# A change to a kernel

A Trainium2 kernel in Tile. Each change is traced through the code before it is run; then its result is given, and at the end why.

## The inputs

From the reference program:

~~~python
D_MODEL = 1024
BATCH = 1
SEQ = 512
DEPTH = 1
PLE_DIM = 256
CONV_WIDTH = 1024
CONV_K = 3
N_HEADS = 4
QK_DIM = 1024
V_DIM = 2048
DK = QK_DIM // N_HEADS
DV = V_DIM // N_HEADS
CHUNK = 64
EPS = 1e-6
SPLIT_SIZES = (CONV_WIDTH, CONV_WIDTH, CONV_WIDTH, CONV_WIDTH,
               QK_DIM, QK_DIM, V_DIM, V_DIM, V_DIM, N_HEADS, N_HEADS,
               D_MODEL, D_MODEL)
N_IN = sum(SPLIT_SIZES)
SPLIT_POINTS = tuple(int(s) for s in np.cumsum(SPLIT_SIZES)[:-1])
kernel_name = "hybrid_shortconv_mlstm_gated_merge"
_drawn_inputs = setup_inputs
def setup_inputs(seed: int = 0) -> dict:
    key = jax.random.key(seed)
    ks = jax.random.split(key, 16)
    nrm = jax.random.normal
    f32 = jnp.float32
    x = nrm(ks[0], (BATCH, SEQ, D_MODEL), f32)
    p = nrm(ks[1], (DEPTH, BATCH, SEQ, PLE_DIM), f32)
    g_mix = 1.0 + 0.02 * nrm(ks[2], (DEPTH, D_MODEL), f32)
    w_in = nrm(ks[3], (DEPTH, D_MODEL, N_IN), f32) * D_MODEL ** -0.5
    conv_w = nrm(ks[4], (DEPTH, CONV_K, CONV_WIDTH), f32) * CONV_K ** -0.5
    conv_b = 0.02 * nrm(ks[5], (DEPTH, CONV_WIDTH), f32)
    w_a_out = nrm(ks[6], (DEPTH, CONV_WIDTH, D_MODEL), f32) * CONV_WIDTH ** -0.5
    gb_noise = 0.1 * nrm(ks[7], (DEPTH, 2 * N_HEADS), f32)
    f_offset = jnp.concatenate([jnp.zeros((N_HEADS,), f32), jnp.linspace(3.0, 6.0, N_HEADS, dtype=f32)])
    b_gates = gb_noise + f_offset
    g_head = 1.0 + 0.02 * nrm(ks[8], (DEPTH, V_DIM), f32)
    w_b_out = nrm(ks[9], (DEPTH, V_DIM, D_MODEL), f32) * V_DIM ** -0.5
    w_o = nrm(ks[10], (DEPTH, D_MODEL, D_MODEL), f32) * D_MODEL ** -0.5
    g_ple = 1.0 + 0.02 * nrm(ks[11], (DEPTH, D_MODEL), f32)
    w_ple_gate = nrm(ks[12], (DEPTH, D_MODEL, D_MODEL), f32) * D_MODEL ** -0.5
    w_ple = nrm(ks[13], (DEPTH, PLE_DIM, D_MODEL), f32) * PLE_DIM ** -0.5
    g_final = 1.0 + 0.02 * nrm(ks[14], (D_MODEL,), f32)
    return {"x": x, "p": p, "g_mix": g_mix, "w_in": w_in, "conv_w": conv_w,
            "conv_b": conv_b, "w_a_out": w_a_out, "b_gates": b_gates,
            "g_head": g_head, "w_b_out": w_b_out, "w_o": w_o, "g_ple": g_ple,
            "w_ple_gate": w_ple_gate, "w_ple": w_ple, "g_final": g_final}
def setup_inputs(seed=0):
    import zlib
    import numpy as np
    out = dict(_drawn_inputs(seed))
    spreads = {}
    factors = {'g_mix': 4.185,
     'conv_b': 44.696,
     'g_head': 64.0,
     'g_ple': 64.0,
     'g_final': 8.251,
     'p': 8.0,
     'w_ple_gate': 8.0,
     'w_ple': 8.0}
    for name, (base, spread) in spreads.items():
        noise = np.random.default_rng([zlib.crc32(name.encode()), seed]).standard_normal(out[name].shape)
        drawn = base * np.exp(spread * noise) if base else spread * noise
        out[name] = __import__('jax').numpy.asarray(drawn.astype(out[name].dtype))
    for name, factor in factors.items():
        out[name] = (out[name] * factor).astype(out[name].dtype)
    return out
~~~

## The kernel

This version passes the check below. Parts that the changes do not touch are left out, as marked.

~~~python
from collections import deque
from contextlib import ExitStack
import concourse.bass as bass
import concourse.tile as tile
from concourse import mybir
from concourse.masks import make_identity
from concourse._compat import with_exitstack
F32 = mybir.dt.float32
F32R = mybir.dt.float32r
AF = mybir.ActivationFunctionType
ALU = mybir.AluOpType
P = 128
S = 512
NT = S // P
D = 1024
KT = D // P
PLE = 256
NH = 4
DK = 256
DV = 512
EPS = 1e-6
NEG = -1e30
XA, BA, CA, ZA = 0, 1024, 2048, 3072
Q, K, V, O, ZB = 4096, 5120, 6144, 8192, 10240
IG, GA, GB = 12288, 12296, 13320
HC = 4
HH = HC // 2
CW = 512
NRAW = 4
@with_exitstack
def hybrid_block(ctx, tc, x, p, g_mix, w_in, conv_w, conv_b, w_a_out, b_gates, g_head,
# ... lines 32 to 34 left out
    ET = mybir.EngineType
    ctx.enter_context(tc.manual_schedule(engines={ET.PE, ET.Activation, ET.DVE, ET.Pool}))
    const = ctx.enter_context(tc.tile_pool(name="const", bufs=1))
    wraw = ctx.enter_context(tc.tile_pool(name="wraw", bufs=NRAW))
    wsplit = ctx.enter_context(tc.tile_pool(name="wsplit", bufs=2))
    ps_mm = ctx.enter_context(tc.tile_pool(name="ps_mm", bufs=4, space=bass.MemoryType.PSUM))
    ps_x = ctx.enter_context(tc.tile_pool(name="ps_x", bufs=4, space=bass.MemoryType.PSUM))
    dram = ctx.enter_context(tc.tile_pool(name="dram", bufs=1, space=bass.MemoryType.DRAM))
    def open_pool(name, bufs=1, **kw):
        c = tc.tile_pool(name=name, bufs=bufs, reuse_waits="tile", **kw)
        return c, c.__enter__()
    def close(*cs):
        for c in cs:
            c.__exit__(None, None, None)
# ... lines 49 to 55 left out
    H2 = S // 2
    def chunk(view, k0, pieces):
        got, pos = [], 0
        for c, n in pieces:
            got.append((view[:, k0:k0 + HC, c:c + n], slice(0, HC), slice(pos, pos + n)))
            pos += n
        chunks.append(got)
        return len(chunks) - 1
    def block(view, pieces, halves=(0, HC)):
        for k0 in halves:
            operands.append((chunk(view, k0, pieces), []))
    def pair(view, p1, p2, on_dve=0):
        where = ((p1, 0), (p1, HC), (p2, HC), (p2, 0)) if on_dve == 2 else ((p1, 0), (p1, HC), (p2, 0), (p2, HC))
        b11, b21, b12, b22 = (chunk(view, k, p) for p, k in where)
        if on_dve == 2:
            b12, b22 = b22, b12
        e2, e3 = (dve if on_dve >= n else None for n in (2, 1))
        t3 = [(b12, b22, e3)]
        operands.extend([(b11, [(b11, b12, None)]), (b21, [] if e3 else t3), (b11, [(b11, b22, e2)]),
                         (b22, t3 if e3 else []), (b11, [(b11, b21, e2)]), (b12, []), (b11, [])])
# ... lines 76 to 94 left out
    spare = {b12[0]: None}
# ... lines 96 to 110 left out
        for to, c, eng in add:
# ... lines 112 to 115 left out
    raws, splits, pieces, active, fresh = {}, {}, deque(), [], []
    def load_raw(between=None):
        i = state["raw"]
        state["raw"] += 1
        raws[i] = spare[i] if i in spare else wraw.tile([P, HC, CW], F32, name=f"wraw{i}", tag="wraw")
        for src, ks, cs in chunks[i]:
            nc.sync.dma_start(raws[i][:, ks, cs], src)
            if between:
                between = between()
        if i in begun:
            active.append(begin_sum(i))
    def add_chunk(to, c, ks):
        for src, _, cs in chunks[c]:
            nc.gpsimd.dma_start(raws[to][:, ks, cs], src[:, ks, :], accum_op=ALU.add)
    def begin_sum(i):
        yield
        yield
        for h in range(2):
            add_chunk(i, begun[i], slice(HH * h, HH * h + HH))
    def load_free():
        while state["raw"] < len(chunks):
            i = state["raw"]
            if (spare[i] is None) if i in spare else (sum(c not in spare for c in raws) >= NRAW):
                break
            load_raw()
    def split_tiles(i, h):
        parts = [wsplit.tile([P, HH, CW], F32R, name=f"w{u}{i}{h}", tag=f"w{u}{h}", align_bytes=256)
                 for u in ("hi", "lo")]
        splits.setdefault(i, []).append(parts)
        return raws[operands[i][0]][:, HH * h:HH * h + HH, :], *parts
    def split_half(i, h, e_lo=None):
        t, hi, lo = split_tiles(i, h)
        act.activation(hi, t, AF.Copy)
        (e_lo or dve).tensor_tensor(lo, t, hi.bitcast(F32), ALU.subtract)
        ks = slice(HH * h, HH * h + HH)
        for to, c, eng in operands[i][1]:
            if eng is not None:
                eng.tensor_tensor(raws[to][:, ks, :], raws[to][:, ks, :], raws[c][:, ks, :], ALU.add)
            else:
                add_chunk(to, c, ks)
        if h == 1:
            done(i)
    def done(i):
        for c in [c for c in raws if last_use[c] == i]:
            del raws[c]
        load_free()
    def queue_split():
        i = state["split"]
        if i < len(operands):
            state["split"] = i + 1
            pieces.extend((i, h) for h in range(2))
    def next_operand(follow=True):
        i = state["use"]
        state["use"] += 1
        while pieces:
            split_half(*pieces.popleft())
        if follow:
            queue_split()
        got = splits.pop(i)
        return [[got[kt // HH][u][:, kt % HH, :] for kt in range(HC)] for u in range(2)]
    def tick():
        new = [g for g in fresh if not next(g, True)]
        fresh.clear()
        if pieces:
            split_half(*pieces.popleft())
        active[:] = [g for g in active if not next(g, True)] + new
    def step(*some):
        tick()
        fresh.extend(g for g in some if g is not None)
    def drain():
        while active or fresh:
            tick()
    def mm3(ps, a, b, first, last, **kw):
        pe.matmul(ps, lhsT=a[0], rhs=b[0], start=first, stop=False, **kw)
        pe.matmul(ps, lhsT=a[0], rhs=b[1], start=False, stop=False, **kw)
        pe.matmul(ps, lhsT=a[1], rhs=b[0], start=False, stop=last, **kw)
    def cut(hi, lo, src, scale=None):
        if scale is None:
            act.activation(hi, src, AF.Copy)
            dve.tensor_tensor(lo, src, hi.bitcast(F32), ALU.subtract)
        else:
            act.activation(hi, src, AF.Copy, scale=scale)
            dve.scalar_tensor_tensor(lo, src, scale, hi.bitcast(F32), ALU.mult, ALU.subtract)
    def newton(e, a, r):
        dve.tensor_tensor(e, a, r, ALU.mult)
        dve.tensor_tensor(e, e, r, ALU.mult)
        dve.tensor_scalar(e, e, -0.5, 1.5, ALU.mult, ALU.add)
    ident = const.tile([P, P], F32, name="ident")
    make_identity(nc, ident)
    cmask = const.tile([P, P], F32, name="cmask")
# ... lines 206 to 208 left out
    mhalf = const.tile([P, NT], F32, name="mhalf")
    pool.memset(mhalf, -0.5)
    ones = const.tile([P, 1], F32, name="ones")
    dve.memset(ones, 1.0)
    ple_d = dram.tile([P, NT, D], F32, name="ple_d")
    mx_d = dram.tile([NH, S], F32, name="mx_d")
    yt_d = [dram.tile([P, 2, HC, H2], F32, name=f"yt_d{h}") for h in range(NH)]
    qk_d = {h: dram.tile([P, 4, S], F32, name=f"qk_d{h}") for h in (1, 3)}
    sg_d = [dram.tile([P, NT, CW], F32, name=f"sg_d{g}") for g in range(4)]
    z_d = {h: dram.tile([P, NT, DV], F32, name=f"z_d{h}") for h in (1, 3)}
    hn_ctx, hnp = open_pool("hn", side="right")
    hn_hi = hnp.tile([P, KT, S], F32R, name="hn_hi", align_bytes=256)
    hn_lo = hnp.tile([P, KT, S], F32R, name="hn_lo", align_bytes=256)
    hn = (hn_hi, hn_lo)
    hs_ctx, hsp = open_pool("hs", side="right")
    hs = {i: [hsp.tile([P, HC, H2], F32R, name=f"hs{i}{u}", align_bytes=256) for u in range(2)] for i in (1, 0, 3, 2)}
    tp_ctx, tp = open_pool("temps")
    def temp(tag, name=None, dt=F32):
        return tp.tile([P, S], dt, name=name or tag, tag=tag, bufs={"c": 3}.get(tag, 2))
    order = ["ma", "mb"]
    def bank(m, tag=None):
        return ps_mm.tile([P, S], F32, name="mm", tag=tag or order[m // 2], bufs=2)
    def block_fm(post=None):
        pss = [None] * 4
        for c in range(2):
            w = next_operand()
            for m in range(4):
                if c == 0:
                    pss[m] = bank(m)
                for kt in range(HC):
                    mm3(pss[m], [u[kt][:, m * P:(m + 1) * P] for u in w], [u[:, c * HC + kt, :] for u in hn],
                        c == 0 and kt == 0, c == 1 and kt == HC - 1)
                step(post(m, pss[m]) if c == 1 else None)
    def block_tm(lhs, post):
        pss = [None] * NT
        for c, (parts, k0) in enumerate(lhs):
            w = next_operand()
            for t in range(NT):
                if c == 0:
                    pss[t] = bank(t)
                for kt in range(HC):
                    mm3(pss[t], [u[:, k0 + kt, t * P:(t + 1) * P] for u in parts], [u[kt] for u in w],
                        c == 0 and kt == 0, c == len(lhs) - 1 and kt == HC - 1)
                step(post(t, pss[t]) if c == len(lhs) - 1 else None)
    def strassen(lhs, sink, fm=False, groups=1, place=None, at_once=False):
        acc, bb, cc, sn, sv = ([None, None] for _ in range(5))
        def product(j, banks, tag, task):
            for g in range(groups):
                w = next_operand()
                x = lhs[j * groups + g]
                for i in range(2):
                    if tag and g == 0:
                        banks[i] = bank(i, tag)
                    for f in (range(2) if fm else (0,)):
                        for kt in range(HC):
                            if fm:
                                f0 = (2 * i + f) * P
                                o, a, b = banks[i][:, f * H2:(f + 1) * H2], [u[kt][:, f0:f0 + P] for u in w], [u[:, kt, :] for u in x]
                            else:
                                o, a, b = banks[i], [u[:, kt, i * P:(i + 1) * P] for u in x], [u[kt] for u in w]
                            mm3(o, a, b, bool(tag) and g == 0 and kt == 0 and f == 0, g == groups - 1 and kt == HC - 1,
                                skip_group_check=not tag or f > 0)
                    step(task(i) if g == groups - 1 else None)
        def snap(to, i, tag, src, scale):
            to[i] = temp(tag)
            act.activation(to[i], src, AF.Copy, scale=scale)
        def out(u, v, op, n, t):
            c = place(n, t) if place else temp("c")
            dve.tensor_tensor(c, u, v, op)
            return c
        def t1(i):
            snap(sn, i, "s", acc[i], 1.0)
            yield
        def t2(i):
            c = out(sn[i], bb[i], ALU.add, 0, i)
            yield
            yield from sink(0, i, c)
        def t3(i):
            snap(sv, i, "v", cc[i], 1.0)
            yield
        def t5(i):
            snap(sn, i, "s", acc[i], -1.0)
            c = out(sn[i], cc[i], ALU.subtract, 1, i)
            yield
            yield from sink(1, i, c)
        def t6(i):
            snap(sn, i, "s", acc[i], -1.0)
            c = out(sn[i], sv[i], ALU.subtract, 1, 2 + i)
            if not at_once:
                yield
            yield from sink(1, 2 + i, c)
        a, b = order
        product(0, acc, a, t1)
        product(1, bb, b, t2)
        product(2, cc, b, t3)
        product(3, cc, None, lambda i: None)
        product(4, acc, None, t5)
        product(5, acc, None, t6)
        product(6, acc, None, lambda i: sink(0, 2 + i, acc[i]))
        order.reverse()
    def sink_conv(c, u, v, ya, ct):
# ... lines 310 to 312 left out
        held = {}
        def taps(f):
            to = v[:, part[f]]
            dve.tensor_scalar(to, u[:, f, 2:], w[f][2], None, ALU.mult)
            for j in range(2):
                dve.scalar_tensor_tensor(to, u[:, f, j:j + H2], w[f][j], to, ALU.mult, ALU.add)
        def put(src, h):
            if not ya:
                ya.extend(hp.tile([P, KT, S], F32R, name=f"ya{i}", tag=t, align_bytes=256) for i, t in enumerate(("qk", "vv")))
            to = [t[:, c:c + 2, h * H2:(h + 1) * H2] for t in ya]
            src = src.rearrange("p (f s) -> p f s", f=2)
            act.activation(to[0], src, AF.Copy)
            yield
            dve.tensor_tensor(to[1], src, to[0].bitcast(F32), ALU.subtract)
        def split(t):
            return t.rearrange("p (f s) -> p f s", f=2)
        def first(i, src):
            if i == 0:
                held["x"] = src
                return
            dve.memset(u[:, :, :2], 0.0)
            dve.tensor_tensor(u[:, :, 2:], split(held["x"]), split(src), ALU.mult)
            for f in range(2):
                yield
                taps(f)
        def second(i, src):
            if i == 0:
                for f in range(2):
                    dve.scalar_tensor_tensor(v[:, part[f]], v[:, part[f]], b[f], src[:, part[f]], ALU.add, ALU.mult)
                return
            z = temp("e", "cz")
            act.activation(z, src, AF.Sigmoid)
            dve.tensor_tensor(v, v, src, ALU.mult)
            yield
            dve.tensor_tensor(v, v, z, ALU.mult)
            yield
            yield from put(v, 0)
        def third(i, src):
            if i == 0:
                held["b"] = src
                return
            z = temp("e", "cz")
            act.activation(z, src, AF.Sigmoid)
            g = held["g"] = ct[0]
            dve.tensor_tensor(g, held["b"], src, ALU.mult)
            yield
            dve.tensor_tensor(g, g, z, ALU.mult)
# ... lines 360 to 376 left out
        def sink(n, t, src):
            yield from ((first, fourth), (second, third))[n][t // 2](t % 2, src)
        return sink
    start_ctx, sp = open_pool("start")
    pin = sp.tile([P, NT, PLE], F32, name="pin", tag="hsf0", align_bytes=256)
# ... lines 382 to 385 left out
    raws[0] = wraw.tile([P, HC, CW], F32, name="wraw0", tag="wraw")
    def load_ple(n):
        for src, ks, cs in chunks[0][2 * n:2 * n + 2]:
            nc.sync.dma_start(raws[0][:, ks, cs], src)
# ... lines 390 to 392 left out
    def keep_warm(n):
        for _ in range(n):
            pe.matmul(warm, lhsT=hn_lo[:, 0, :P], rhs=hn_lo[:, 0, :], start=True, stop=True)
    keep_warm(6)
    pT = [sp.tile([P, 2, S], F32R, name=f"pT{i}", tag="pT" if i else "hsf1", align_bytes=256) for i in range(2)]
    wg = sp.tile([P, KT, P], F32R, name="wg", align_bytes=256)
    prow = sp.tile([64, P], F32, name="prow")
    wg_raw = sp.tile([P, KT, 2 * NH], F32, name="wg_raw")
    bg = sp.tile([NH, 2], F32, name="bg")
    ss = sp.tile([P, NT], F32, name="ss")
    tmp = [sp.tile([P, NT], F32, name=f"rtmp{i}") for i in range(3)]
    ples = [temp(u, f"ple{i}") for i, u in enumerate("cccessvv")]
    xin = sp.tile([P, NT, D], F32, name="xin", tag="xin")
    hnf = sp.tile([P, KT, S], F32, name="hnf")
# ... lines 407 to 421 left out
    prm = const.tile([P, 64], F32, name="prm")
# ... lines 423 to 428 left out
    def turn_p(k):
        pt = bank(k)
        for t in range(NT):
            pe.transpose(pt[:, t * P:(t + 1) * P], pin[:, t, k * P:(k + 1) * P], ident)
        return pt
    def square_x(t):
        act.activation(sq, xin[:, t, :], AF.Square, accum_out=ss[:, t:t + 1])
    def power_x(t):
        dve.tensor_scalar(tmp[0][:, t:t + 1], ss[:, t:t + 1], 1.0 / D, EPS, ALU.mult, ALU.add)
        pool.tensor_tensor(tmp[1][:, t:t + 1], tmp[0][:, t:t + 1], mhalf[:, :1], ALU.pow)
    def scale_x(t):
        a, r, e = (u[:, t:t + 1] for u in tmp)
        dve.scalar_tensor_tensor(e, r, a, r, ALU.mult, ALU.mult)
        dve.tensor_scalar(e, e, -0.5, 1.5, ALU.mult, ALU.add)
        dve.tensor_scalar(xin[:, t, :], xin[:, t, :], r, e, ALU.mult, ALU.mult)
    def turn_x(k):
        pt = ps_x.tile([P, S], F32, name="pt", tag="x")
        for t in range(NT):
            pe.transpose(pt[:, t * P:(t + 1) * P], xin[:, t, k * P:(k + 1) * P], ident)
        cut(hn_hi[:, k, :], hn_lo[:, k, :], pt, gm[:, k:k + 1])
    def join_x(k):
        dve.tensor_tensor(hnf[:, k:k + 2, :], hn_hi[:, k:k + 2, :].bitcast(F32), hn_lo[:, k:k + 2, :].bitcast(F32), ALU.add)
    def keep_ple(t, n, ps, on_dve=False):
        u = ples[4 * n + t]
        if on_dve:
            dve.tensor_copy(u, ps)
        else:
            act.activation(u, ps, AF.Copy)
    for h in range(2):
        split_tiles(0, h)
    def split_quarter(q, e_lo):
        hi, lo = (u[:, q % HH, :] for u in splits[0][q // HH])
        raw = raws[0][:, q, :]
        act.activation(hi, raw, AF.Copy)
        e_lo.tensor_tensor(lo, raw, hi.bitcast(F32), ALU.subtract)
    def quarter(q):
        hi, lo = (u[:, q % HH, :] for u in splits[0][q // HH])
        return hi, lo, raws[0][:, q, :]
    def low(hi, lo, src):
        dve.tensor_tensor(lo, src, hi.bitcast(F32), ALU.subtract)
    ptp = turn_p(0)
    dve.tensor_copy(pT[0][:, 0, :], ptp)
    hi, lo, raw = quarter(0)
    act.activation(hi, raw, AF.Copy)
    low(pT[0][:, 0, :], pT[1][:, 0, :], ptp)
    low(hi, lo, raw)
# ... lines 475 to 486 left out
    def ple_part(ps, n, k, t):
        mm3(ps, [u[:, k, t * P:(t + 1) * P] for u in pT], [whi[2 * n + k], wlo[2 * n + k]], k == 0, k == 1)
    pss = [ps_x.tile([P, S], F32, name="mmp", tag="x") for t in range(NT)]
    for i, (a, b) in enumerate(((pT[0], whi), (pT[1], whi), (pT[0], wlo))):
        for t in range(NT):
            pe.matmul(pss[t], lhsT=a[:, 0, t * P:(t + 1) * P], rhs=b[0], start=i == 0, stop=False)
    for t in range(NT):
        ple_part(pss[t], 0, 1, t)
    power_x(0)
    keep_ple(0, 0, pss[0], True)
    power_x(1)
    for hi, lo, raw in quarters:
        act.activation(hi, raw, AF.Copy)
        low(hi, lo, raw)
    keep_ple(1, 0, pss[1])
# ... lines 502 to 513 left out
    pt = ps_x.tile([P, S], F32, name="pt", tag="x")
# ... lines 515 to 527 left out
        src = wg_raw[:, :, g * NH:(g + 1) * NH]
# ... lines 529 to 531 left out
    for n in range(2):
        for t in range(NT):
            nc.sync.dma_start(ple_d[:, t, n * CW:(n + 1) * CW], ples[4 * n + t])
    load_free()
    pss = [bank(m) for m in range(4)]
# ... lines 537 to 539 left out
    for h in range(2):
        for m in range(4):
            for kt in range(HH):
                mm3(pss[m], [u[:, kt, m * P:(m + 1) * P] for u in w[h]], [u[:, h * HH + kt, :] for u in hn],
                    h == 0 and kt == 0, False)
            if h == 0:
                turn_x(HC + m)
# ... lines 547 to 550 left out
    def left():
        a11, a12 = (hnf[:, c * HC:(c + 1) * HC, :H2] for c in range(2))
        a21, a22 = (hnf[:, c * HC:(c + 1) * HC, H2:] for c in range(2))
        hsf = [sp.tile([P, HC, H2], F32, name=f"hsf{i}", tag=f"hsf{i}", align_bytes=256) for i in range(2)]
        yield
# ... lines 556 to 562 left out
        for i, src, scale in ((0, hsf[0], 1.0), (3, a12, 1.0), (1, hsf[1], -1.0), (2, a21, 1.0)):
            act.activation(hs[i][0], src, AF.Copy, scale=scale)
            if low:
                dve.scalar_tensor_tensor(*low)
            low = (hs[i][1], src, scale, hs[i][0].bitcast(F32), ALU.mult, ALU.subtract)
            yield
        dve.scalar_tensor_tensor(*low)
    hq = [[u[:, c * HC:(c + 1) * HC, v * H2:(v + 1) * H2] for u in hn] for c, v in ((0, 0), (1, 0), (1, 1))]
    hn_lhs = [hq[0], hq[1], hs[0], hs[3], hs[1], hs[2], hq[2]]
    def keep_qk(m, ps, wait=None):
        u = temp("eevv"[m], "qk_s")
        act.activation(u, ps, AF.Copy)
        if wait is None:
            nc.gpsimd.dma_start(qk_d[1][:, m, :], u)
        else:
            wait.append(u)
        yield
    B = nc.vector.STREAM_SQUARE_SIZE
    rows32 = sp.tile([B, 8, S], F32, name="rows", tag="xin")
    rows = rows32[:NH]
    turned = sp.tile([B, 14, P], F32, name="turned")
    li, lf, la, u1, off, bcf, ul0f, mxf = (rows[:, i, :] for i in range(8))
    bc, ul0, mx, lfv = (u.rearrange("h (t l) -> h t l", l=P) for u in (bcf, ul0f, mxf, lf))
    PAIR = {(j, t): t * (t + 1) // 2 + j for t in range(NT) for j in range(t + 1)}
    ul = rows[:, 2:5, :].rearrange("h a b -> h (a b)").rearrange("h (n s) -> h n s", s=P)
    mrow = lf
    carry = const.tile([NH, NT], F32, name="carry")
    def gate_rows():
        pool.memset(rows32[:, 1:5, :], 0.0)
        for g, dst in enumerate((li, lf)):
            act.activation(dst, psg[64 + 32 * g:64 + 32 * g + NH, :], AF.Identity, bias=bg[:, g:g + 1])
        yield
        for g, dst in enumerate((li, lf)):
            dve.tensor_tensor(dst, dst, psg[32 * g:32 * g + NH, :], ALU.add)
        yield
        act.activation(la, lf, AF.Abs)
# ... lines 599 to 611 left out
        yield
        act.activation(ul[:, 0, :], ul0[:, 0, :], AF.Copy)
        for t in range(1, NT):
            n0, n1 = PAIR[(0, t - 1)], PAIR[(0, t)]
            act.activation(ul[:, n1:n1 + t, :], ul[:, n0:n0 + t, :], AF.Identity, bias=bc[:, t - 1, P - 1:P])
            act.activation(ul[:, n1 + t, :], ul0[:, t, :], AF.Copy)
        for t in range(NT):
            if t == 0:
                init = -3.0e38
            else:
                dve.tensor_tensor(carry[:, t:t + 1], mx[:, t - 1, P - 1:P], bc[:, t - 1, P - 1:P], ALU.add)
                init = carry[:, t:t + 1]
            dve.tensor_tensor_scan(mx[:, t, :], ul0[:, t, :], ul0[:, t, :], init, ALU.max, ALU.max)
            if t % 2:
                yield
# ... lines 627 to 633 left out
    colsb = const.tile([P, 56], F32, name="colsb")
    enm = const.tile([P, NT, NH], F32, name="enm")
    cols = const.tile([P, 8, NT], F32, name="cols")
    w = next_operand()
    psg = ps_x.tile([P, S], F32, name="psg", tag="x")
    for k in range(KT):
        pe.matmul(psg, lhsT=wg[:, k, :], rhs=hn_hi[:, k, :], start=k == 0, stop=False)
        pe.matmul(psg, lhsT=wg[:, k, :], rhs=hn_lo[:, k, :], start=False, stop=k == KT - 1)
    active.append(gate_rows())
    active.append(left())
    for m in range(4):
        for kt in range(HC):
            mm3(pss[m], [u[kt][:, m * P:(m + 1) * P] for u in w], [u[:, HC + kt, :] for u in hn],
                False, kt == HC - 1)
        step(keep_qk(m, pss[m]))
    def sink_gate(g):
        def sink(n, t, src):
            sg = temp("e", "sg") if n == 0 and t > 1 else src
            act.activation(sg, src, AF.Sigmoid)
            nc.scalar.dma_start(sg_d[g + n][:, t, :], sg)
            yield
        return sink
    qk_0 = []
    block_fm(lambda m, ps: keep_qk(m, ps, qk_0))
    drain()
    close(start_ctx)
    POFF = [0, 512, 896, 1152]
    T0 = [0, 128, 256, 384]
    def ptile(u, j, t):
        a = POFF[j] + (t - j) * P
        return u[:, a:a + P]
    def turning(h, half):
        both = hp.tile([P, 2, NT, DV], F32, name="yc", tag="vv", align_bytes=256)
        spare, blocks, spread = both[:, 0], both[:, 0], both[:, 1].rearrange("p t v -> p (t v)")
        n = NT
        if half:
            n = NT // 2
            blocks, spread = both[:, 1, :n], both[:, 1, n:].rearrange("p t v -> p (t v)")
        spread = spread.rearrange("p (v s) -> p v s", v=HC)
        def turn(y, t):
            dve.transpose(blocks[:, t % n, :], y[:, t, :])
        def move(i, on_dve):
            b, q = divmod(i, P // B)
            src = blocks[b * B:(b + 1) * B].rearrange("p t (v q a) -> p t v q a", q=P // B, a=B)[:, :, :, q]
            dst = spread[q * B:(q + 1) * B].rearrange("p v (t b a) -> p t v b a", t=n, a=B)[:, :, :, b]
            if on_dve:
                dve.tensor_copy(dst, src)
            else:
                act.activation(dst, src, AF.Copy)
        def put(i):
            nc.gpsimd.dma_start(yt_d[h][:, i], spread if half else spread[:, :, i * H2:(i + 1) * H2])
        return turn, move, put, spare
    def moves(move, plan):
        todo = deque(range((P // B) ** 2))
        for n_act, n_dve in plan:
            for i in range(max(n_act, n_dve)):
                if i < n_act:
                    move(todo.popleft(), False)
                if i < n_dve:
                    move(todo.popleft(), True)
            yield
        assert not todo
    def finish(h, y, tools):
        turn, move, put, _ = tools or turning(h, False)
        if h % 2 == 0:
            yield from moves(move, [(2, 0), (2, 0), (3, 0), (3, 0), (2, 0), (1, 0), (2, 0), (1, 0)])
            put(0)
            for t in (2, 3):
                turn(y, t)
                yield
            yield from moves(move, [(0, 1), (0, 1), (1, 3), (1, 1), (2, 2), (2, 2)])
            put(1)
            return
        for _ in range(4):
            yield
        for ts in ((0,), (1,), (2,), (3,)) if h == 1 else ((0, 1), (), (2,), (3,)):
            for t in ts:
                turn(y, t)
            yield
        yield from moves(move, [(1, 1)] * 8 if h == 1 else [(3, 0), (3, 1), (2, 1), (1, 1), (2, 2)])
        for i in range(2):
            put(i)
    def qk_tile():
        both = hp.tile([P, 2, 4, S], F32R, name="qk", tag="qk", align_bytes=256)
        return [both[:, i] for i in range(2)]
    def recut(h, raw, qk):
        for _ in range(7):
            yield
        for m in range(4):
            nc.sync.dma_start(raw[:, m, :], qk_d[h][:, m, :])
        yield
        yield
        yield
        qk.extend(qk_tile())
        for m in range(4):
            cut(qk[0][:, m, :], qk[1][:, m, :], raw[:, m, :])
            if m < 3:
                yield
    den, dabs, inv, hss, hr, *htmp = (cols[:, i, :] for i in range(8))
    mxbs = []
    def load_maxima(h):
        mxbs.append(hq2.tile([P, S], F32, name="mxb"))
        nc.scalar.dma_start(mxbs[0], mx_d[h].partition_broadcast(P))
    def scores(h, qk, pr, pp, done):
# ... lines 738 to 747 left out
        mxd = hq2.tile([P, NT, P], F32, name="mxd")
# ... lines 749 to 753 left out
        for k in range(NT + 3):
            if k < NT:
                t0 = min(T0[k], 256)
                sc[k] = ps_x.tile([P, S], F32, name="sc", tag="x")
# ... lines 758 to 766 left out
            if k - 2 in sl:
                act.activation(pr[0][:, sl[k - 2]], pp[:, sl[k - 2]], AF.Copy)
            if k - 3 in sl:
                dve.tensor_tensor(pr[1][:, sl[k - 3]], pp[:, sl[k - 3]], pr[0][:, sl[k - 3]].bitcast(F32), ALU.subtract)
# ... lines 771 to 786 left out
            dve.tensor_copy(sums[:B, b, :], sums[b * B:(b + 1) * B, 0, :])
        for c in range(P // B):
            dve.reduce_sum(den[c * B:(c + 1) * B, :], sums[:B].rearrange("p b (t c) -> p c t b", c=P // B)[:, c],
                           mybir.AxisListType.X)
        dve.scalar_tensor_tensor(dabs, den, -1.0, den, ALU.mult, ALU.max)
        dve.tensor_tensor(dabs, dabs, enm[:, :, h], ALU.max)
        dve.reciprocal(inv, dabs)
    def head(h, qk):
        vv = []
        def sink_qk(n, t, src):
            fs, ps = slice(2 * (t % 2), 2 * (t % 2) + 2), slice(t // 2 * H2, (t // 2 + 1) * H2)
            src = src.rearrange("p (f s) -> p f s", f=2)
            if n == 1:
                nc.gpsimd.dma_start(qk_d[h + 1][:, fs, ps], src)
                return
            for _ in range(4 if t < 2 else 0):
                yield
            if not qk:
                qk.extend(qk_tile())
            cut(*[u[:, fs, ps] for u in qk], src)
            yield
        if h == 2:
            strassen(hn_lhs, sink_qk, True)
        pr = [hq2.tile([P, 1280], F32R, name=f"pr{i}", align_bytes=256) for i in range(2)]
        pp = hq2.tile([P, 1280], F32, name="pp")
        gt = []
        def sink_vo(n, t, src):
            if n == 0:
                if not vv:
                    both = hp.tile([P, 2, NT, DV], F32R, name="vv", tag="vv", align_bytes=256)
                    vv.extend(both[:, i] for i in range(2))
                act.activation(vv[0][:, t, :], src, AF.Copy)
                if t < 2:
                    yield
# ... lines 821 to 828 left out
        def scored():
            both = hp.tile([P, 2, NT, DV], F32, name="gty", tag="qk", align_bytes=256)
            gt.extend(both[:, i] for i in range(2))
            if h % 2:
                nc.gpsimd.dma_start(gt[0], z_d[h])
        active.append(scores(h, qk, pr, pp, scored))
        strassen(hn_lhs, sink_vo)
        gt, y = gt
        def weighted_sum(t, ps):
            dve.tensor_scalar(y[:, t, :], ps, inv[:, t:t + 1], None, ALU.mult)
            junk = temp("e", "junk")
            act.activation(junk, y[:, t, :], AF.Square, accum_out=hss[:, t:t + 1])
            yield
        for t in range(NT):
            ps = ps_x.tile([P, S], F32, name="pv", tag="x")
# ... lines 844 to 846 left out
        def norm(t):
            dve.scalar_tensor_tensor(y[:, t, :], y[:, t, :], hr[:, t:t + 1], gt[:, t, :], ALU.mult, ALU.mult)
        def rsqrt():
            a, r, e = htmp
            dve.tensor_scalar(a, hss, 1.0 / DV, EPS, ALU.mult, ALU.add)
            pool.tensor_tensor(r, a, mhalf, ALU.pow)
            yield
            newton(e, a, r)
            dve.tensor_tensor(hr, r, e, ALU.mult)
            for t in range(NT) if h % 2 else ():
                norm(t)
                if t == 1:
                    yield
        def sink_z(n, t, src):
            sz = temp("e", "sz")
            act.activation(sz, src, AF.Sigmoid)
            if n == 1:
                dve.tensor_tensor(src, sz, src, ALU.mult)
                nc.gpsimd.dma_start(z_d[h + 1][:, t, :], src)
                yield
                return
            dve.tensor_tensor(sz, sz, src, ALU.mult)
            dve.tensor_tensor(gt[:, t, :], gt[:, t, :], sz, ALU.mult)
            yield
            norm(t)
            yield
            if t < 2:
                yield
                if not tools:
                    tools.extend(turning(h, True))
                tools[0](y, t)
                yield
        tools = []
        active.append(rsqrt())
        if h % 2 == 0:
            strassen(hn_lhs, sink_z)
        return y, tools
    hp_ctx, hp = open_pool("heads")
    hq_ctx, hq2 = open_pool("scores")
    load_maxima(0)
    qks = [qk_tile()] + [[] for _ in range(3)]
    for h in range(NH):
        y, tools = head(h, qks[h])
        active.append(finish(h, y, tools))
        if h % 2 == 0:
            active.append(recut(h + 1, tools[3], qks[h + 1]))
            strassen(hn_lhs, sink_gate(h))
    close(hq_ctx)
    ya = []
    mp_ctx, mp = open_pool("merge")
    m = mp.tile([P, NT, D], F32, name="m", tag="m")
    cv_ctx, cvp = open_pool("conv")
    cu = cvp.tile([P, 2, H2 + 2], F32, name="cu")
    cv = cvp.tile([P, S], F32, name="cv")
    ct = [m[:, 2 + i, CW:] for i in range(2)]
    for c in range(0, KT, 2):
        strassen(hn_lhs, sink_conv(c, cu, cv, ya, ct), True)
    close(hs_ctx, hn_ctx)
    yf_ctx, yfp = open_pool("yf", side="right")
    wb_ctx, wbp = open_pool("wb", side="right")
    yf = {h: (wbp if h == 3 else yfp).tile([P, 2, HC, H2], F32, name=f"yf{h}", tag=f"yf{h}", align_bytes=256) for h in (0, 2, 1, 3)}
    for h in (0, 2, 1, 3):
        nc.gpsimd.dma_start(yf[h], yt_d[h])
    hsf = wbp.tile([P, 2, HC, H2], F32, name="yhs", tag="yhs", align_bytes=256)
    hsf = [hsf[:, g] for g in range(2)]
    units = {}
    def left_high(k):
        j, g = divmod(k, 2)
        a11, a21, a12, a22 = (yf[2 * g + r][:, v] for r, v in ((0, 0), (0, 1), (1, 0), (1, 1)))
        src = (a11, a12, hsf[g], a12, a11, a21, a22)[j]
        both = wbp.tile([P, 2, HC, H2], F32R, name=f"l{k}", tag=f"ring{k % 3}", align_bytes=256)
        units[k] = [both[:, u] for u in range(2)]
        scale = -1.0 if j == 4 else 1.0
        act.activation(units[k][0], src, AF.Copy, scale=scale)
        return lambda: dve.scalar_tensor_tensor(both[:, 1], src, scale, both[:, 0].bitcast(F32), ALU.mult, ALU.subtract)
    def scale_head(h):
        for v in range(HC):
            act.activation(yf[h][:, :, v, :], yf[h][:, :, v, :], AF.Copy, scale=gh[:, HC * h + v:HC * h + v + 1])
    def left_first():
        for _ in range(5):
# ... lines 927 to 948 left out
    def left_heads():
        yield
        for k in range(3, 14):
# ... lines 952 to 954 left out
            low()
            made.append(k)
            if k == 5:
                spare[place_b12] = wbp.tile([P, HC, CW], F32, name="wraws", tag="yhs", align_bytes=256)
                load_free()
            if k == 3:
                yield
                dve.tensor_tensor(yf[3][:, 0], yf[2][:, 0], yf[3][:, 0], ALU.subtract)
    sgb = deque()
    todo = deque((n, t) for n, ts in ((0, (0, 1)), (1, range(NT)), (0, (2, 3))) for t in ts)
    def load_gate(to):
        if todo:
            n, t = todo.popleft()
            nc.gpsimd.dma_start(to, sg_d[n][:, t, :])
            sgb.append(to)
    def gate_conv(n):
        sga = [temp(u, "sga") for u in "sscc"]
        for t in range(NT):
            nc.sync.dma_start(sga[t], sg_d[2 + n][:, t, :])
        def post(t, ps):
            dve.tensor_tensor(m[:, t, n * CW:(n + 1) * CW], sga[t], ps, ALU.mult)
            yield
        return post
    active.append(left_first())
    block_tm([(ya, 0), (ya, HC)], gate_conv(0))
    close(cv_ctx)
    sg_ctx, sgp = open_pool("gates")
    for i in range(4):
        load_gate(temp("e", "sgb") if i > 1 else sgp.tile([P, S], F32, name=f"sgx{i}"))
    block_tm([(ya, 0), (ya, HC)], gate_conv(1))
    la = hp.tile([P, 2, 2, HC, H2], F32R, name="la", tag="qk", align_bytes=256)
    xr = hp.tile([P, NT, D], F32, name="xr", tag="vv", align_bytes=256)
# ... lines 987 to 992 left out
    def quarter_turned(h, n):
        pts = [ps_x.tile([P, S], F32, name="pth", tag="x") for _ in range(2)]
        for i in range(HC):
            for t in range(2):
                k = n * HC + i
                pe.transpose(pts[i // 2][:, (i % 2) * H2 + t * P:(i % 2) * H2 + (t + 1) * P],
                             m[:, 2 * h + t, k * P:(k + 1) * P], ident)
        return [(slice(2 * i, 2 * i + 2), pts[i].rearrange("p (f s) -> p f s", f=2)) for i in range(2)]
    def cut_quarter(to, q):
        for ks, pt in q:
            cut(*[u[:, ks, :] for u in to], pt)
    made = []
    def keep_quarter(to, q):
        for ks, pt in q:
            act.activation(to[:, ks, :], pt, AF.Copy)
    def lefts_1():
        assert len(made) == 14 or max(made) >= 11
        q = quarter_turned(0, 1)
        yield
        keep_quarter(f21, q)
        q = quarter_turned(0, 0)
        yield
        keep_quarter(f22, q)
        dve.tensor_tensor(f1, f22, f21, ALU.subtract)
        yield
        cut(*o_s1, f1)
    def lefts_2():
        q = quarter_turned(1, 1)
        yield
        cut_quarter(o_a11, q)
        yield
        for ks, pt in q:
            f11.append((ks, temp("c", "f11")))
            act.activation(f11[-1][1].rearrange("p (f s) -> p f s", f=2), pt, AF.Copy)
    def lefts_3():
        yield
# ... lines 1029 to 1031 left out
        yield
        act.activation(o_s2[0], f1, AF.Copy, scale=-1.0)
        cut_quarter(o_a12, q)
        yield
# ... lines 1036 to 1043 left out
        u = yfp.tile([P, 2, HC, H2], F32R, name="lc", tag="yf2", align_bytes=256)
        o_a22.extend(u[:, v] for v in range(2))
        act.activation(o_a22[0], f22, AF.Copy)
        yield
        cut(*o_s3, f21)
        yield
        dve.tensor_tensor(o_a22[1], f22, o_a22[0].bitcast(F32), ALU.subtract)
    def sink_heads(n, t, src):
        sg = sgb.popleft()
        mc = m[:, t, n * CW:(n + 1) * CW]
        dve.tensor_tensor(sg, sg, src, ALU.mult)
        dve.tensor_tensor(mc, mc, sg, ALU.add)
        yield
        if n == 1 and t % 2:
            active.append((lefts_1, lefts_2)[t // 2]())
        yield
        load_gate(sg)
    def load_x():
        for _ in range(14):
            yield
        for t in (2, 3, 0, 1):
            yield
            for n in range(2):
                nc.scalar.dma_start(xs[t][:, n * CW:(n + 1) * CW], x[0, t * P:(t + 1) * P, n * CW:(n + 1) * CW])
    active.append(left_heads())
    active.append(load_x())
    strassen(units, sink_heads, groups=2, at_once=True)
    close(wb_ctx, sg_ctx)
    ep_ctx, ep = open_pool("end")
    wo_ctx, wop = open_pool("wo", side="right")
    ls = wop.tile([P, 2, 2, HC, H2], F32R, name="ls", tag="ls", align_bytes=256)
    o_s4, o_s3 = ([ls[:, i, v] for v in range(2)] for i in range(2))
    lb = ep.tile([P, 2, 2, HC, H2], F32R, name="lb", tag="lb", align_bytes=256)
    o_s2, o_a12 = ([lb[:, i, v] for v in range(2)] for i in range(2))
    gfin = ep.tile([P, D], F32, name="gfin")
    ess = ep.tile([P, NT, 2], F32, name="ess")
    etot = ep.tile([P, NT], F32, name="etot")
    er = ep.tile([P, NT], F32, name="er")
    etmp = [ep.tile([P, NT], F32, name=f"etmp{i}") for i in range(3)]
    half = [slice(0, CW), slice(CW, D)]
    ple = {}
    def load_ends():
        u = wop.tile([P, NT, D], F32, name="ple", tag="ls", align_bytes=256)
        for t in (2, 3, 0, 1):
            nc.sync.dma_start(u[:, t, :], ple_d[:, t, :])
            ple[t] = u[:, t, :]
        nc.sync.dma_start(gfin, g_final.partition_broadcast(P))
    h2 = {}
    def turn_to(h, n):
        if h not in h2:
            u = (hp if h else ep).tile([P, 2, KT, H2], F32R, name="h2", tag=("lb", "qk")[h], align_bytes=256)
            h2[h] = [u[:, v] for v in range(2)]
        pts = [ps_x.tile([P, S], F32, name="ptk", tag="x") for _ in range(2)]
        at = [pts[i % 2][:, i // 2 * H2:(i // 2 + 1) * H2] for i in range(HC)]
        for i in range(HC):
            for t in range(2):
# ... lines 1100 to 1102 left out
        if (h, n) == (0, 0):
            for i in range(HC):
                k = n * HC + i
                cut(h2[h][0][:, k, :], h2[h][1][:, k, :], at[i], gp[:, k:k + 1])
            return
        to = yf[1][:, 1]
        for i in range(HC):
            k = n * HC + i
            act.activation(to[:, i, :], at[i], AF.Copy, scale=gp[:, k:k + 1])
        yield
        cut(*[u[:, n * HC:(n + 1) * HC, :] for u in h2[h]], to)
# ... lines 1114 to 1132 left out
    def square(t, n):
        act.activation(temp("c", "esq"), xs[t][:, half[n]], AF.Square, accum_out=ess[:, t, n:n + 1])
    for left, banks, tag, row, n, op, last in (
# ... lines 1136 to 1144 left out
        for i in range(2):
            if tag:
                banks[i] = ps_x.tile([P, S], F32, name="mmb", tag="x") if tag == "x" else bank(i, tag)
# ... lines 1148 to 1152 left out
    def norm_scale():
        yield
        a, r, e = etmp
        dve.tensor_tensor(etot, ess[:, :, 0], ess[:, :, 1], ALU.add)
        dve.tensor_scalar(a, etot, 1.0 / D, EPS, ALU.mult, ALU.add)
        pool.tensor_tensor(r, a, mhalf, ALU.pow)
        yield
        newton(e, a, r)
        dve.tensor_tensor(er, r, e, ALU.mult)
    active.append(norm_scale())
    fss = ep.tile([P, NT, 4], F32, name="fss")
    xg = mp.tile([P, NT, D], F32, name="xg", tag="m")[:, :, half[0]]
    def gated(ps, t, c):
        sl = xs[t][:, c]
        g = temp("e")[:, :c.stop - c.start]
        act.activation(g, ps, AF.Sigmoid, scale=er[:, t:t + 1])
        dve.tensor_tensor(g, g, ple[t][:, c], ALU.mult)
        dve.tensor_tensor(sl, sl, g, ALU.add)
    def squares(t, c, i):
        act.activation(temp("c")[:, :c.stop - c.start], xs[t][:, c], AF.Square, accum_out=fss[:, t, i:i + 1])
    def gate_embedding(t, ps):
        gated(ps, t, half[0])
        yield
        squares(t, half[0], 0)
        pool.tensor_tensor(xg[:, t, :], xs[t][:, half[0]], gfin[:, half[0]], ALU.mult)
    def lhs_x(t, k):
        return [u[:, k, t % 2 * P:(t % 2 + 1) * P] for u in h2[t // 2]]
    pss = [None] * NT
    w = {}
    for c, ts in ((0, (2, 3)), (1, (2, 3)), (1, (0, 1)), (0, (0, 1))):
# ... lines 1183 to 1193 left out
    base = ep.tile([P, NT], F32, name="base")
    wl = []
    def last_part(t, cs, a, b, ps):
        for c in cs:
            if c == len(wl):
                wl.append(next_operand())
            for kt in range(HC):
                mm3(ps[:, :b - a], lhs_x(t, c * HC + kt), [u[kt][:, a:b] for u in wl[c]], c == 0 and kt == 0, c == 1 and kt == HC - 1)
            tick()
    fs = ep.tile([P, NT], F32, name="fs")
    def power(t, i):
        a, r, _ = (u[:, t:t + 1] for u in etmp)
        dve.tensor_scalar(a, fss[:, t, i:i + 1], 1.0 / D, base[:, t:t + 1], ALU.mult, ALU.add)
        pool.tensor_tensor(r, a, mhalf[:, :1], ALU.pow)
    def final_scale(t):
        a, r, e = (u[:, t:t + 1] for u in etmp)
        dve.scalar_tensor_tensor(e, r, a, r, ALU.mult, ALU.mult)
        dve.tensor_scalar(e, e, -0.5, 1.5, ALU.mult, ALU.add)
        dve.tensor_tensor(fs[:, t:t + 1], r, e, ALU.mult)
    def final(t, n, on_act=False):
        y = temp("sv"[n], "y")
        f = fs[:, t:t + 1]
        if n:
            dve.scalar_tensor_tensor(y, xs[t][:, half[1]], f, gfin[:, half[1]], ALU.mult, ALU.mult)
        elif on_act:
            act.activation(y, xg[:, t, :], AF.Copy, scale=f)
        else:
            dve.tensor_scalar(y, xg[:, t, :], f, None, ALU.mult)
        (nc.scalar if on_act else nc.sync).dma_start(out[0, t * P:(t + 1) * P, half[n]], y)
# ... lines 1223 to 1228 left out
    psl = ps_x.tile([P, S], F32, name="mml", tag="x")
# ... lines 1230 to 1261 left out
_INS = ["x", "p", "g_mix", "w_in", "conv_w", "conv_b", "w_a_out", "b_gates", "g_head",
        "w_b_out", "w_o", "g_ple", "w_ple_gate", "w_ple", "g_final"]
def kernel(**inputs):
# ... lines 1265 to 1269 left out
    for name in _INS:
        a = np.ascontiguousarray(inputs[name])
        arrays[f"in_{name}"] = a
        args.append(nc.dram_tensor(f"in_{name}", a.shape, mybir.dt.from_np(a.dtype), kind="ExternalInput").ap())
    args.append(nc.dram_tensor("out_0", (1, S, D), F32, kind="ExternalOutput").ap())
# ... lines 1275 to 1279 left out
~~~

## The check

Each version is built for the chip and then run in the instruction-level simulator with its race detector on. The run must end, and the outputs must be finite and agree with the reference within bounds. A version can fail by a data race, a semaphore race, a deadlock, NaN or inf, wrong values, a read of memory that it has not written, or a refusal by the build. The simulator fills memory that was never written with NaN and refuses most reads of bytes that still belong to an earlier tile. Tile gives a tile its slot at its first write; tiles of one tag take their slots in the order in which the code first writes them, while other ready work may be reordered; a deadlock over slots is found when the kernel is built.

## Change 1, to the kernel above

~~~diff
--- before.py
+++ after.py
@@ -662,57 +662,36 @@
     def ptile(u, j, t):
         a = POFF[j] + (t - j) * P
         return u[:, a:a + P]
-    def turning(h, half):
+    def turning(h):
         both = hp.tile([P, 2, NT, DV], F32, name="yc", tag="vv", align_bytes=256)
-        spare, blocks, spread = both[:, 0], both[:, 0], both[:, 1].rearrange("p t v -> p (t v)")
-        n = NT
-        if half:
-            n = NT // 2
-            blocks, spread = both[:, 1, :n], both[:, 1, n:].rearrange("p t v -> p (t v)")
-        spread = spread.rearrange("p (v s) -> p v s", v=HC)
+        blocks, spare = (both[:, i] for i in range(2))
         def turn(y, t):
-            dve.transpose(blocks[:, t % n, :], y[:, t, :])
-        def move(i, on_dve):
-            b, q = divmod(i, P // B)
-            src = blocks[b * B:(b + 1) * B].rearrange("p t (v q a) -> p t v q a", q=P // B, a=B)[:, :, :, q]
-            dst = spread[q * B:(q + 1) * B].rearrange("p v (t b a) -> p t v b a", t=n, a=B)[:, :, :, b]
-            if on_dve:
-                dve.tensor_copy(dst, src)
-            else:
-                act.activation(dst, src, AF.Copy)
-        def put(i):
-            nc.gpsimd.dma_start(yt_d[h][:, i], spread if half else spread[:, :, i * H2:(i + 1) * H2])
-        return turn, move, put, spare
-    def moves(move, plan):
-        todo = deque(range((P // B) ** 2))
-        for n_act, n_dve in plan:
-            for i in range(max(n_act, n_dve)):
-                if i < n_act:
-                    move(todo.popleft(), False)
-                if i < n_dve:
-                    move(todo.popleft(), True)
-            yield
-        assert not todo
+            dve.transpose(blocks[:, t, :], y[:, t, :])
+        def put(i, b):
+            for q in range(P // B):
+                src = blocks[b * B:(b + 1) * B, 2 * i:2 * i + 2].rearrange("p t (v q a) -> p v t q a", q=P // B, a=B)[:, :, :, q]
+                dst = yt_d[h][q * B:(q + 1) * B, i].rearrange("p v (t b a) -> p v t b a", b=P // B, a=B)[:, :, :, b]
+                nc.sync.dma_start(dst, src)
+        return turn, put, spare
     def finish(h, y, tools):
-        turn, move, put, _ = tools or turning(h, False)
-        if h % 2 == 0:
-            yield from moves(move, [(2, 0), (2, 0), (3, 0), (3, 0), (2, 0), (1, 0), (2, 0), (1, 0)])
-            put(0)
-            for t in (2, 3):
-                turn(y, t)
-                yield
-            yield from moves(move, [(0, 1), (0, 1), (1, 3), (1, 1), (2, 2), (2, 2)])
-            put(1)
-            return
-        for _ in range(4):
-            yield
-        for ts in ((0,), (1,), (2,), (3,)) if h == 1 else ((0, 1), (), (2,), (3,)):
+        turn, put, _ = tools or turning(h)
+        for _ in range(0 if h % 2 == 0 else 4):
+            yield
+        for i, ts in enumerate(((0,), (1,)) if h == 1 else ((0, 1), (), ())) if h % 2 else ():
             for t in ts:
                 turn(y, t)
             yield
-        yield from moves(move, [(1, 1)] * 8 if h == 1 else [(3, 0), (3, 1), (2, 1), (1, 1), (2, 2)])
-        for i in range(2):
-            put(i)
+        for b in range(P // B):
+            put(0, b)
+            yield
+        for _ in range(4 if h % 2 == 0 else 0):
+            yield
+        for t in (2, 3):
+            turn(y, t)
+            yield
+        for b in range(P // B):
+            put(1, b)
+            yield
     def qk_tile():
         both = hp.tile([P, 2, 4, S], F32R, name="qk", tag="qk", align_bytes=256)
         return [both[:, i] for i in range(2)]
@@ -799,7 +778,7 @@
             if n == 1:
                 nc.gpsimd.dma_start(qk_d[h + 1][:, fs, ps], src)
                 return
-            for _ in range(4 if t < 2 else 0):
+            for _ in range(8 if t < 2 else 0):
                 yield
             if not qk:
                 qk.extend(qk_tile())
@@ -873,7 +852,7 @@
             if t < 2:
                 yield
                 if not tools:
-                    tools.extend(turning(h, True))
+                    tools.extend(turning(h))
                 tools[0](y, t)
                 yield
         tools = []
@@ -889,7 +868,7 @@
         y, tools = head(h, qks[h])
         active.append(finish(h, y, tools))
         if h % 2 == 0:
-            active.append(recut(h + 1, tools[3], qks[h + 1]))
+            active.append(recut(h + 1, tools[2], qks[h + 1]))
             strassen(hn_lhs, sink_gate(h))
     close(hq_ctx)
     ya = []
~~~

### Trace

1. The diff, hunk by hunk.
- Hunk 1: `turning` loses `half`, `move` and `spread`. In tile `yc` (tag "vv"), `blocks` becomes `both[:, 0]` and `spare` becomes `both[:, 1]`. `put(i, b)` issues four `nc.sync` DMAs from `blocks` to `yt_d[h]`. `moves` is removed and `finish` is re-timed.
- Hunk 2: `sink_qk` yields 8 times instead of 4 for t < 2 before `qk_tile()` (tag "qk").
- Hunk 3: `turning(h)` is called without the flag.
- Hunk 4: `recut` takes `tools[2]`, which is `spare`.

2. Shapes in `put`. B is `STREAM_SQUARE_SIZE`, the 32×32 block of the VectorE transpose, so P // B = 4.
- `blocks[b*32:(b+1)*32, 2i:2i+2]` is [32, 2, 512]. After the rearrange and `[:, :, :, q]` it is [p 32, v 4, t 2, a 32]. One partition row of `both` is 2·4·512 = 4096 elements. The steps are p 4096, v 128, t 512, a 1.
- `yt_d[h]` is [128, 2, 4, 256]. `[q*32:(q+1)*32, i]` is [32, 4, 256], and after `[:, :, :, b]` it is [32, 4, 2, 32]. The steps are p 2048, v 256, t 128, a 1.
- Counts match: 8192 elements, 32 KiB, in runs of 128 bytes.

3. Is the layout that of the old path? `dve.transpose` puts y[32b + a, t, 32c + r] at blocks[32b + r, t, 32c + a], with c = 4v + q. The DMA takes that element to partition 32q + r, index v, column 128·(t − 2i) + 32b + a. This is feature 128v + 32q + r at token 128t + 32b + a, as `move` followed by `put` produced. For i = 1, b = 3, q = 3: source partitions 96..127, last offset 3·512 + 3·128 + 96 + 31 = 2047. The destination column is 128 + 96 + 31 = 255. Both are in bounds, and the 32 DMAs of a head name each element once.

4. Is the DMA operand legal? Source SBUF, destination DRAM, both F32, so no cast and no accumulate is asked of the SP queue. The SBUF side takes partitions from dim 0 only, and the last dim is contiguous. Descriptors: 32·8 = 256 runs over 16 engines, 16 each.
The remaining question is the rank of the pattern. Do any dims merge?
- Source: v and t would merge if 128 = 2·512, which is false. t and a would merge if 512 = 32, also false. Four dims remain.
- Destination: v and t merge, because 256 = 2·128, giving [2048×32, 128×8, 1×32]. p does not merge, since 2048 ≠ 8·128. Three dims remain.
- The source still has four dims, so the transfer needs four dims. Swapping v and t does not help: the source would need 512 = 4·128, which holds, but the destination would need 128 = 4·256, which does not.
Among the printed DMAs, the richest reduce to three dims: `qk_d[h + 1][:, fs, ps]` is [128, 2, 256], `view[:, k0:k0 + HC, c:c + n]` is [128, 4, n], and the old `put` was [128, 4, 256]. The new `put` is the first printed transfer that cannot be brought below four. The Trainium skill does not say how many dims a static DMA pattern may carry. The suspicion stays open and would be met at build time.

5. Even heads, h = 0 and 2: who writes before `put` reads? `sink_z` runs `tools[0](y, t)` for t = 0 and 1. These sinks come from `t2` (second product), long before `head` returns, so `tools` is filled. In `finish` the first two loops are empty for even h. Ticks 1–4 run `put(0, 0..3)`, which read `blocks[:, 0:2]`, already written. Ticks 5–8 are idle. `turn(y, 2)` comes at tick 9 and `turn(y, 3)` at tick 10, and `put(1, b)` at ticks 11–14 reads `blocks[:, 2:4]`.
`norm(2)` and `norm(3)` come from `sink(0, 2 + i, acc[i])` of the last product. The last of these is started by `step`, is appended ahead of `finish`, and reaches `norm(3)` on its second tick. The old code turned t = 2 at tick 9 as well, and here too the normed data precede the turn.

6. Does `finish` end within the following `strassen`? That call has 7 products × 2 steps = 14 ticks. The last `put(1, 3)` is traced at tick 14. The next tile of tag "vv" is `vv` in `sink_vo` of the next head, first written at `t2`, several ticks later. All readers of `yc` are therefore traced before that write.

7. `recut` with `spare = both[:, 1]`, shape [128, 4, 512]. Its loads come at tick 8 on `nc.sync`, into bytes that `turn` and `put` never touch now. `qk_tile()` and the first `cut` come at tick 11, and the last `cut` at tick 14. `qk_tile()` takes the one slot of tag "qk" from `gty`, whose last reader is `turn(y, 3)` at tick 10 on VectorE. The reader is ahead of the new write in program order, so no cycle forms here.

8. Odd head h = 1. Ticks 1–4 idle, then `turn(y, 0)` at tick 5 and `turn(y, 1)` at tick 6. `put(0, ·)` runs at ticks 7–10, `turn(y, 2)` at 11, `turn(y, 3)` at 12, and `put(1, ·)` at 13–16. These ticks fall in `strassen(hn_lhs, sink_qk, True)` of head 2.
When is `qk_tile()` first written? `t2(0)` is handed to `step` at tick 3 and runs `out` at tick 4. It enters the sink at tick 5, and eight yields use ticks 5–12. The `cut` comes at tick 13, after `turn(y, 3)` at tick 12. Hunk 2 closes this hazard by one tick.

9. Does the longer delay hold tag "c" (bufs 3) too long? `t2(0)` and `t2(1)` write "c" at ticks 4 and 5, and their cuts come at ticks 13 and 14. `t5(0)` writes the third at tick 10. `t5(1)` needs a fourth slot at tick 11, with slots held by t2(0), t2(1) and t5(0). The last is read by the `gpsimd` DMA to `qk_d`, traced at tick 11: `t5(0)` sits in `active`, but `tick` runs the fresh `t5(1)` first. If slots come from a free pool, the freed slot is t5(0)'s, whose DMA reads what its earlier `out` wrote, and the wait resolves. If the oldest slot is awaited, the VectorE `out` at tick 11 stands ahead of the `cut` at tick 13 in a manually ordered queue, which is a slot deadlock found at build. With 4 yields the cut came at tick 9, before this point. This is a second, conditional suspicion.

10. Head 3. Ticks 1–4 idle, turns 0 and 1 at tick 5, two idle ticks, `put(0, ·)` at 8–11, turns at 12 and 13, `put(1, ·)` at 14–17. `ya` takes tags "qk" and "vv" in `put` of `sink_conv`. `second(1)` comes from the last product, handed over at tick 14, and calls `put` at tick 17, after `finish` in `active`. `fourth` is left out, so an earlier `put` cannot be checked.

11. Removed waits and space. ScalarE and VectorE lose the `move` copies. The DRAM read `dma_start(yf[h], yt_d[h])` now depends on 32 writes to a pool tile, which Tile tracks. No tile grows.

12. Weighing. Layout, bounds and write-before-read close in steps 3, 5, 7 and 8. Two build-time suspicions remain. The four-dim DMA of step 4 is met first, when `put(0, 0)` of head 0 is traced, and does not depend on the schedule. The "c" slot cycle of step 9 comes later and is conditional. The forecast is a refusal by the build of the DMA in `put`, with a slot deadlock as the next most likely failure.

Verdict before the run: the build refuses it (chance of passing: 22 in 100).

### Result

The version deadlocked.

~~~text
DeadlockException: Deadlock detected!
Tile c_2675 (needed by I-2676, InstTensorTensor from kernel.py::277) is waiting for a slot of tag 'c' (without tag= or offset=, a tile's tag is its name) of pool 'temps' (bufs=3); all of that tag's slots are held by c_2363, c_2396, c_2639.
Tile wraw29_2775 (needed by I-2776, InstDMACopy from kernel.py::122) is waiting for a slot of tag 'wraw' of pool 'wraw' (bufs=4); all of that tag's slots are held by wraw25_2295, wraw26_2436, wraw27_2573, wraw28_2645.
If the tiles on a line above must be live at the same time, raise bufs= for their tag or give some of them another tag.
  line 1254, in kernel: with tile.TileContext(nc) as tc:
~~~

## Trying a fix

Step 9 suspected this tag: the message's `c_2675`, wanted by line 277's `out`, is the sixth "c" tile (`t6(1)`'s), facing three held slots. The 8-yield line set it off. A repair needs cuts at tick 9 again, hence head 1's turns finished by tick 8; `blocks` has room for all four.

~~~diff
--- before.py
+++ after.py
@@ -678,8 +678,13 @@
         for _ in range(0 if h % 2 == 0 else 4):
             yield
-        for i, ts in enumerate(((0,), (1,)) if h == 1 else ((0, 1), (), ())) if h % 2 else ():
-            for t in ts:
-                turn(y, t)
-            yield
+        for t in range(NT) if h % 2 else ():
+            turn(y, t)
+            yield
+        for b in range(P // B) if h % 2 else ():
+            put(0, b)
+            put(1, b)
+            yield
+        if h % 2:
+            return
         for b in range(P // B):
             put(0, b)
@@ -779,5 +784,5 @@
                 nc.gpsimd.dma_start(qk_d[h + 1][:, fs, ps], src)
                 return
-            for _ in range(8 if t < 2 else 0):
+            for _ in range(4 if t < 2 else 0):
                 yield
             if not qk:
~~~

Odd heads turn at ticks 5 to 8 and store at 9 to 12. The "qk" tile of head 2 is then written at tick 9, after its predecessor's last reader, and the first "c" slot is free before tick 11. Head 3 stores before `ya` takes "vv". Even heads stay as changed. The remaining risk is the four-dim DMA of step 4: it passed tracing, but a later build stage could still refuse it. A pass is more likely than not. Chance of passing: 77 in 100.

The patched version was refused by the build.

~~~text
ValueError: Unable to balance aps with more than 3 dims for APs yt_d0_90 and yc_1321 with shapes [32, 8, 1, 32] and [32, 4, 2, 32]; aps [[2048, 32], [128, 8], [1, 1], [1, 32]] and [[4096, 32], [128, 4], [512, 2], [1, 32]]
  Generated at kernel.py:674
  line 1259, in kernel: with tile.TileContext(nc) as tc:
~~~

### A second try, on top of the first

The deadlock over tag "c" no longer appears; the second fault, the one that step 4 suspected, now shows. The message names `yt_d0_90` and `yc_1321`, so the transfer is head 0's `put`. The destination's printed pattern is [2048, 32], [128, 8], [1, 1], [1, 32]: v and t have merged. The source's is [4096, 32], [128, 4], [512, 2], [1, 32], where v steps 128 and t steps 512, so nothing merges. Matching them needs four dims, and the build allows three. The rearranges in `put` set it off. A repair has to drop one dim. Fixing t does so: each transfer becomes [32, 4, 32], with steps 4096, 128, 1 against 2048, 256, 1. Two such transfers write exactly the old bytes, keeping the direct store. No other printed DMA has the slip.

~~~diff
--- before.py
+++ after.py
@@ -670,7 +670,8 @@
         def put(i, b):
             for q in range(P // B):
-                src = blocks[b * B:(b + 1) * B, 2 * i:2 * i + 2].rearrange("p t (v q a) -> p v t q a", q=P // B, a=B)[:, :, :, q]
-                dst = yt_d[h][q * B:(q + 1) * B, i].rearrange("p v (t b a) -> p v t b a", b=P // B, a=B)[:, :, :, b]
-                nc.sync.dma_start(dst, src)
+                for t in range(2):
+                    src = blocks[b * B:(b + 1) * B, 2 * i + t].rearrange("p (v q a) -> p v q a", q=P // B, a=B)[:, :, q]
+                    dst = yt_d[h][q * B:(q + 1) * B, i].rearrange("p v (t b a) -> p v t b a", b=P // B, a=B)[:, :, t, b]
+                    nc.sync.dma_start(dst, src)
         return turn, put, spare
     def finish(h, y, tools):
~~~

Both sides have three dims of 32, 4 and 32 elements, with a contiguous last dim, so the refusal should go. A head now issues 64 stores instead of 32, each naming distinct bytes; Tile orders them after the turns and before the read into `yf`. No tile grows and no VectorE or ScalarE work moves. The remaining risk is a later fault in the run, such as wrong values, but step 3's index arithmetic holds per t. Chance of passing: 86 in 100.

The patched version passed the check.

The pass confirms the two patches together: the stores at three dims and the ordering without a slot cycle. It was not run on a chip. The patch cures both faults for the check. It gives up hunk 2's longer delay and the new spacing of the odd heads. "A repair needs cuts at tick 9 again" is false: a first `cut` by tick 10 also precedes `t5(1)`'s `out`, and `t2(1)` is cut at tick 10 anyway.

## Why change 1 failed

A slot frees only after the last access to its tile, here a read, and `manual_schedule` keeps DVE in program order. An `out` that waits for a "c" slot therefore blocks the later `cut` that would free one. Four yields had kept both cuts ahead of the fourth write. Why `t6(0)`'s slot (`c_2639`) is not free when `t6(1)`'s `out` wants `c_2675` rests on what holds back its `gpsimd` DMA.

The second fault has its own rule, stated by the second message: after merging, a DMA's two patterns must pair in at most three dims. The old `put` was [128, 4, 256].

On a chip. The build stops while the instructions are being ordered, so no program exists and nothing reaches a chip.

The trace in hindsight. Step 9 suspected a slot cycle over tag "c", but at `t5(1)`'s `out` rather than `t6(1)`'s, and left it as "a second, conditional suspicion". Its assumption that under a free pool "the wait resolves" holds for `t5(1)`: the message's third holder is `t6(0)`'s later tile `c_2639`, not `t5(0)`'s. When `t6(1)`'s `out` is traced at tick 13, none of the three holders had a reader traced yet, while four yields had finished both cuts by tick 10.

Step 4 was right to suspect the four-dim pattern, which the build did refuse. Step 12 went wrong on the order: "The four-dim DMA of step 4 is met first, when `put(0, 0)` of head 0 is traced". Tracing went past those DMAs, the build stopped on slots, and the refusal came only once the slot cycle was gone.

Step 8 credited the longer delay with closing the "qk" hazard and did not weigh it against step 9. Two other slips are harmless. In step 5 the last sink joins `active` behind `finish`, not ahead of it, because `tick` appends `new` at the end. In step 8 ticks 15 and 16 fall in the next `strassen`, since this call has 14 ticks.

Step 10 is false where it says that `second(1)` comes from the last product and calls `put` at tick 17. The table in `sink` gives the last product to `fourth`. `second` is n = 1 with t < 2, so it comes from `t5`. `t5(1)` reaches `put` at tick 14 and first writes the "vv" tile of `ya` at tick 15, before `put(1, 2)` and `put(1, 3)` read `yc` at ticks 16 and 17. No message names this overlap, and the patched version ends head 3's `put` calls at tick 12.

To carry over. When a change moves a tile's last reader later under a manual schedule, count the tag's writes up to that reader against `bufs`. Treat a counted overrun, whose write precedes a freeing reader on the same engine, as a fault in its own right, unless another slot is sure to be freed without waiting for that write. Count a DMA's dims after merging too: one fault of the build can hide behind another.
